# A change to a kernel

A Trainium2 kernel in raw Bass. Each change is traced through the code before it is run; then its result is given, and at the end why.

## The inputs

From the reference program:

~~~python
D_MODEL = 1024
BATCH = 1
SEQ = 512
DEPTH = 1
ATTN_HEAD_DIM = 64
ATTN_WIDTH = D_MODEL // 2
ATTN_HEADS = ATTN_WIDTH // ATTN_HEAD_DIM
GLA_HEADS = 4
GLA_VAL_WIDTH = D_MODEL // 2
GLA_KEY_WIDTH = GLA_VAL_WIDTH // 2
GLA_DK = GLA_KEY_WIDTH // GLA_HEADS
GLA_DV = GLA_VAL_WIDTH // GLA_HEADS
GLA_GATE_RANK = 16
GLA_TAU = 16.0
GLA_CHUNK = 64
MIX_WIDTH = ATTN_WIDTH + GLA_VAL_WIDTH
IN_SPLITS = (ATTN_WIDTH, ATTN_WIDTH, ATTN_WIDTH,
             GLA_KEY_WIDTH, GLA_KEY_WIDTH, GLA_VAL_WIDTH, GLA_VAL_WIDTH, 2 * GLA_GATE_RANK)
IN_WIDTH = sum(IN_SPLITS)
DILATED_BRANCHES = ((128, 1), (512, 4), (2048, 16))
HALF_SPAN = 64
T5_BUCKETS = 32
T5_MAX_DISTANCE = 1024
NEG_INF = -1e30
N_EXPERTS = 32
TOP_K = 4
D_FF = D_MODEL
SWIGLU_LIMIT = 7.0
SWIGLU_ALPHA = 1.702
MOE_BLOCK = 128
NORM_EPS = 1e-5
kernel_name = "hybrid_dilated_attn_gla_moe_encoder"
_drawn_inputs = setup_inputs
def setup_inputs(seed: int = 0) -> dict:
    key = jax.random.key(seed)
    ks = jax.random.split(key, 20)
    f32 = jnp.float32
    nrm = lambda k, shape, s: jax.random.normal(k, shape, f32) * s
    return {
        "x": nrm(ks[0], (BATCH, SEQ, D_MODEL), 1.0),
        "norm1_g": 1.0 + nrm(ks[1], (DEPTH, D_MODEL), 0.02),
        "w_in": nrm(ks[2], (DEPTH, D_MODEL, IN_WIDTH), D_MODEL ** -0.5),
        "rel_bias": nrm(ks[3], (T5_BUCKETS, ATTN_HEADS), 0.5),
        "gla_wg_fwd": nrm(ks[4], (DEPTH, GLA_GATE_RANK, GLA_KEY_WIDTH), GLA_GATE_RANK ** -0.5),
        "gla_bg_fwd": nrm(ks[5], (DEPTH, GLA_KEY_WIDTH), 0.1),
        "gla_wg_bwd": nrm(ks[6], (DEPTH, GLA_GATE_RANK, GLA_KEY_WIDTH), GLA_GATE_RANK ** -0.5),
        "gla_bg_bwd": nrm(ks[7], (DEPTH, GLA_KEY_WIDTH), 0.1),
        "gla_norm_g": 1.0 + nrm(ks[8], (DEPTH, GLA_VAL_WIDTH), 0.02),
        "w_out": nrm(ks[9], (DEPTH, MIX_WIDTH, D_MODEL), MIX_WIDTH ** -0.5),
        "norm2_g": 1.0 + nrm(ks[10], (DEPTH, D_MODEL), 0.02),
        "router_w": nrm(ks[11], (DEPTH, D_MODEL, N_EXPERTS), D_MODEL ** -0.5),
        "router_b": nrm(ks[12], (DEPTH, N_EXPERTS), 0.01),
        "moe_w1": nrm(ks[13], (DEPTH, N_EXPERTS, D_MODEL, 2 * D_FF), D_MODEL ** -0.5),
        "moe_b1": nrm(ks[14], (DEPTH, N_EXPERTS, 2 * D_FF), 0.01),
        "moe_w2": nrm(ks[15], (DEPTH, N_EXPERTS, D_FF, D_MODEL), D_FF ** -0.5),
        "moe_b2": nrm(ks[16], (DEPTH, N_EXPERTS, D_MODEL), 0.01),
        "final_g": 1.0 + nrm(ks[17], (D_MODEL,), 0.02),
    }
def setup_inputs(seed=0):
    import zlib
    import numpy as np
    out = dict(_drawn_inputs(seed))
    spreads = {}
    factors = {'moe_b1': 8.0, 'moe_b2': 8.0, 'final_g': 2.874}
    for name, (base, spread) in spreads.items():
        noise = np.random.default_rng([zlib.crc32(name.encode()), seed]).standard_normal(out[name].shape)
        drawn = base * np.exp(spread * noise) if base else spread * noise
        out[name] = __import__('jax').numpy.asarray(drawn.astype(out[name].dtype))
    for name, factor in factors.items():
        out[name] = (out[name] * factor).astype(out[name].dtype)
    return out
~~~

## The kernel

This version passes the check below. Parts that the changes do not touch are left out, as marked.

~~~python
from contextlib import ExitStack
import numpy as np
import concourse.bass as bass
from concourse import mybir
F32 = mybir.dt.float32
I32 = mybir.dt.int32
U32 = mybir.dt.uint32
ALU = mybir.AluOpType
ACT = mybir.ActivationFunctionType
AX = mybir.AxisListType
P = 128
D, SEQ = 1024, 512
NT, NK = SEQ // P, D // P
# ... lines 14 to 22 left out
E, TOPK, FF = 32, 4, 1024
NF = FF // P
LIMIT, ALPHA = 7.0, 1.702
SLOTS = 96
GR = 32
NG = SLOTS // GR
NJ = P // GR
THR = (SEQ - 1) // SLOTS
MAXO = SEQ * TOPK // (SLOTS + 1)
HALF = (MAXO + 1) // 2
OV_COLS = E * THR
COLS = E + OV_COLS + 1
# ... lines 35 to 37 left out
TW = SEQ + 3 * P
# ... lines 39 to 41 left out
CJ = CTK + NT
CSN = CJ + 1
NCF = CSN + SLOTS
V1, V2, VB, VG, NV = 0, 8, 16, 20, 24
def ranks_of_slots():
    i = np.arange(SLOTS)
    return GR * (i // GR) + 8 * (i % 4) + i % GR // 4
def shape_constants():
# ... lines 50 to 55 left out
    cf[:, CTH:CTK] = SLOTS * np.arange(1, THR + 1)
    cf[:, CTK:CJ] = NJ * (P * np.arange(NT)[None, :] + p[:, None] - PAD)
    cf[:, CJ] = NJ * PAD + p // GR
    cf[:, CSN:NCF] = ranks_of_slots() + 1
# ... lines 60 to 76 left out
    oh[33, 0:SEQ] = NJ * (np.arange(SEQ) - PAD)
# ... lines 78 to 80 left out
def pre_jobs():
    jobs = [(("vec",), "v")]
    def turned_n(t):
        return [(("nT", t, q), "a" if t and q else "v") for q in range(2)]
    jobs += turned_n(0) + turned_n(1) + [(("rel", 0), "v"), (("rel", 1), "a")] + turned_n(2) + turned_n(3)
    jobs += [(("gqk", c), "a") for c in range(4)] + [(("gz",), "v")]
    jobs += [(("aq", c), "a") for c in range(4)] + [(("gate", i), "v") for i in range(4)]
    jobs += [(("ak", c), "a") for c in range(4)]
# ... lines 89 to 92 left out
    for t in range(NT):
        jobs += scores(0, t) + [(("gv", t), "a")]
    jobs += [(("kst", i), "a") for i in range(4)]
    for t in range(NT):
        jobs += scores(1, t) + [(("av", t), "a")] + [(("ds", t, par), "v") for par in ds_halves(t)]
    jobs += turned(0, "vaaa") + turned(1, "vaaa") + scores(2, 0) + [(("pv", 0), "a")]
    jobs += turned(2, "vaaa") + scores(2, 1) + turned(3, "vaaa") + scores(2, 2) + scores(2, 3)
    for t in range(NT):
        jobs += [(("at", t, par), "v") for par in range(2)] + [(("go", t), "v")]
        if t == 0:
            jobs += [(("pv", 1), "a")]
        jobs += scores(3, t) + [(("o", t, par), "a") for par in range(2)]
    jobs += turned(4, "avav") + turned(5, "avav") + turned(6, "avav") + [(("pv", 2), "a")]
    jobs += turned(7, "avav") + [(("pv", 3), "a")]
    jobs += [(("gT", h), "a") for h in range(HG)]
    jobs = [(name, e, j % 8) for j, (name, e) in enumerate(jobs)]
    ring = 0
    late = []
    for t in range(NT):
        if t:
            late += [(("xT", t - 1, 0), "a"), (("xT", t - 1, 1), "v"), (("lg", t - 1), "v")]
        late += [(("wo", t, 0), "v")]
        if t:
            late += [(("rank", t - 1), "v")]
# ... lines 117 to 127 stand in the diff
    ctx = ExitStack()
    def sem(name):
        return ctx.enter_context(nc.semaphore(name))
    SIZE = 53208
    RING = 40960
    mem = ctx.enter_context(nc.sbuf_tensor("mem", [P, SIZE], F32))
    def view(at, *shape, parts=P, dt=F32):
        n = int(np.prod(shape))
        assert at + n <= SIZE
        a = mem[0:parts, at:at + n]
        if dt is not F32:
            a = a.bitcast(dt)
        if len(shape) == 2:
            a = a.rearrange("p (a b) -> p a b", a=shape[0])
        if len(shape) == 3:
            a = a.rearrange("p (a b c) -> p a b c", a=shape[0], b=shape[1])
        if len(shape) == 4:
            a = a.rearrange("p (a b c d) -> p a b c d", a=shape[0], b=shape[1], c=shape[2])
        return a
    W1 = [view(16384 * q, NK, 2 * FF) for q in range(2)]
    W2 = view(32768, NF, D)
# ... lines 149 to 154 left out
    XN = view(o_qk, NT, D)
# ... lines 156 to 170 left out
    WO = view(32768, NK, D)
# ... lines 172 to 179 left out
    G2 = view(take(D), D)
    RHS = [view(take(2 * TOPK * E), TOPK, E, 2) for _ in range(2)]
    ONS = [view(take(TOPK * SLOTS), TOPK, SLOTS) for _ in range(2)]
    OHT = [view(take(TOPK * E), TOPK, E) for _ in range(2)]
    LG = view(take(E), E)
    OHV = view(take(TOPK * E), TOPK, E)
    MSEL = view(take(NT * E), NT, E)
    MSUM = [view(take(E), E) for _ in range(2)]
    JUNK2 = view(take(512), 512)
    FST, RK = view(take(TOPK), TOPK), view(take(1), 1)
    assert at <= o_ks, at
    X = view(RING, NT, D)
    o_l = RING
    HB = view(o_l, NG, 2 * FF // NJ)
    SGM = view(o_l + 1536, NG, FF // NJ)
    ACTV = view(o_l + 2304, NG, FF // NJ)
    YB = view(o_l + 2304, NG, D // NJ)
    ATT = view(o_l + 3072, NG, NF, GR)
    o_t = RING + 4096
# ... lines 199 to 206 stand in the diff
    OH0 = [view(at + 2 * COLS * (t % NG) + 2 * E + SLOTS * (t // NG), SLOTS) for t in range(NT)]
    SEL = [view(at + 2 * COLS * g + 2 * E + 2 * SLOTS, P) for g in range(NG)]
    TAB = view(at, NG, COLS, 2)
    TABI = view(take(2 * NG * COLS), NG, COLS, 2, dt=I32)
    T96 = view(take(2 * E), 2 * E, parts=SLOTS)
    CMP = view(take(E * THR), E, THR)
    NB, BE = view(take(E), E), view(take(E), E)
    PAIR = view(take(HALF), HALF, parts=GR)
    BLK = view(take(2), 2, parts=GR)
# ... lines 216 to 227 stand in the diff
    KEPT, VLK = view(o_t + 4096 - 4, 1), view(o_t + 4096 - 3, NG)
    FAR = view(o_t + 4096 - 8, NG, dt=I32)
    assert at <= o_t + 4 * TW + 2048, at
    at = o_t + 4 * TW + 2048
    o_av = o_t + 4 * TW
    AV = view(o_av, NT, 512)
    MSK = view(o_av, 2, 512)
# ... lines 235 to 238 left out
    G2Q = view(o_zt, D // NJ)
    B1Q, B1T = view(o_wg, 2 * FF // NJ), view(o_zt, 2 * FF // NJ)
    B2Q, B2T = view(o_gz, D // NJ), view(o_t + 1536, D // NJ)
    CF = view(take(NCF), NCF)
# ... lines 243 to 247 left out
    st4 = view(take(NT), NT)
# ... lines 249 to 252 left out
    IXF = view(take(NT * TOPK), NT, TOPK)
    GT = view(take(NT * TOPK), NT, TOPK)
    g4 = view(take(NT), NT)
    RA = view(take(NT * TOPK), NT * TOPK)
# ... lines 257 to 262 left out
    assert at <= SIZE, at
    at = o_ci
    o_pay = take(NT * TOPK * 2)
    PAY, PAYI = view(o_pay, NT, TOPK, 2), view(o_pay, NT, TOPK, 2, dt=I32)
    DST = view(take(NT * TOPK), NT * TOPK, dt=I32)
    OVC = view(take(TOPK * THR), TOPK, THR)
    OV, SA, NO = (view(take(TOPK), TOPK) for _ in range(3))
# ... lines 270 to 272 left out
    assert at <= o_ci + 2 * P, at
    XF = view(0, NT, D)
    FG = view(4096, D)
    JUNKF = view(5120, D)
    OHL, ROW = view(6144, NG, SEQ), view(6144 + NG * SEQ, SEQ)
    def quarters(a):
        return a.rearrange("p (j n) -> p j n", j=NJ)
    ident = CF[:, CI:CI + P]
    ones = CF[:, CO:CO + P]
    above = CF[:, CU:CU + P]
    thr = CF[:, CTH:CTH + THR].unsqueeze(1)
    banks = ctx.enter_context(nc.psum_tensor("banks", [P, 8 * 512], F32))
    bank = [banks[:, 512 * i:512 * (i + 1)] for i in range(8)]
    Y_AT = (banks[:, 1536:1792], banks[:, 1792:2048], banks[:, 2048:2304])
    TOTAL = [banks[:, 2048 * half:2048 * (half + 1)].rearrange("p (j n) -> p j n", j=NJ)[:, :, 256 * q:256 * (q + 1)]
             for half, q in ((1, 0), (1, 1), (0, 0), (0, 1))]
    rel_d = nc.dram_tensor("rel_d", [HA, REL], F32)
    hn_d = nc.dram_tensor("hn_d", [SEQ, D], F32)
    sum_d = nc.dram_tensor("sum_d", [SEQ * NJ, D // NJ], F32)
    tab_d = nc.dram_tensor("tab_d", [SLOTS * OV_COLS, 2], I32)
    jobs = pre_jobs()
    index = {name: j for j, (name, _, _) in enumerate(jobs)}
    emptied, before = [], []
    count, last = {"v": 0, "a": 0}, {}
    for j, (_, e, b) in enumerate(jobs):
# ... lines 298 to 303 left out
    def bank_of(name):
        return bank[jobs[index[name]][2]]
    def wait_empty(eng, *names):
        most = {}
        for n in names:
            j = index[n]
            most[jobs[j][1]] = max(most.get(jobs[j][1], 0), emptied[j])
        for e, v in most.items():
            eng.wait_ge(bank_empty[e], v)
    def wait_full(eng, name):
        eng.wait_ge(bank_full, index[name] + 1)
# ... lines 315 to 334 left out
    s_hx, s_hn, s_hst = sem("x_by_norm2_ready"), sem("h_ready"), [sem(f"h{t}_stored") for t in range(NT)]
# ... lines 336 to 340 left out
    s_w1 = [[sem(f"w1_{'ab'[q]}{k}_loaded") for k in range(NK // 2)] for q in range(2)]
    s_w2 = [sem(f"w2_half{f}_loaded") for f in range(2)]
    s_used = sem("weight_slot_used")
    s_idx, s_gath, s_yst = sem("indices_copied"), sem("tokens_gathered"), sem("y_added")
    s_xt = sem("xt_ready")
    s_sel = sem("spread_loaded")
    s_oh0, s_g2q = sem("first_onehot_ready"), sem("norm2_quarters_loaded")
# ... lines 348 to 350 left out
    s_at, s_yf, s_yn = sem("act_t_ready"), sem("y_full"), sem("y_ready")
    s_b2, s_b2p, s_yb = sem("b2_loaded"), sem("b2_spread"), sem("y_with_b2_ready")
# ... lines 353 to 358 left out
    USES = NK // 2 + 2
    LATE = 3
    STEPS = 9
    N_FULL, N_PAIRS, N_EARLY = 0, 1, 2
# ... lines 363 to 366 left out
    def _(sp):
        def load_x(t):
            sp.dma_start(X[:, t, :], x[t * P:(t + 1) * P, :]).then_inc(s_x[t], 16)
# ... lines 370 to 381 left out
        sp.dma_start(CF[:, P:NCF], const_f[:, P:NCF]).then_inc(s_const, 16)
# ... lines 383 to 391 left out
        sp.dma_start(G2, bass.AP(norm2_g.tensor, 0, [[0, P], [1, D]])).then_inc(s_rw, 16)
        sp.dma_start(RB, bass.AP(router_b.tensor, 0, [[0, P], [1, E]])).then_inc(s_rw, 16)
        sp.dma_start(WO, w_out.rearrange("(k p) n -> p k n", p=P)).then_inc(s_wo, 16)
        def static_w1(q, k, e):
            sp.dma_start(W1[q][:, 2 * k:2 * k + 2, :],
                         w1[e].rearrange("(p k) n -> p k n", k=NK)[:, 2 * k:2 * k + 2, :]).then_inc(s_w1[q][k], 16)
# ... lines 398 to 406 left out
        for j in range(NJ):
            sp.dma_start(G2Q[GR * j:GR * (j + 1), :], bass.AP(norm2_g.tensor, j * (D // NJ), [[0, GR], [1, D // NJ]])).then_inc(s_g2q, 16)
        for g in range(NG):
            sp.dma_start(SEL[g], const_late[:, g * P:(g + 1) * P]).then_inc(s_sel, 16)
        sp.wait_ge(s_tz, 16)
        sp.dma_start(B1Q[::GR, :], b1[0, :].rearrange("(j n) -> j n", j=NJ)).then_inc(s_b1, 16)
        sp.dma_start(B2Q[::GR, :], b2[0, :].rearrange("(j n) -> j n", j=NJ)).then_inc(s_b2, 16)
        rows = sum_d.ap().rearrange("(t p j) n -> t p (j n)", p=P, j=NJ)
        for t in range(NT):
            wait_full(sp, ("wo", t, 1))
            quarter = slice(512 * t, 512 * (t + 1))
            sp.dma_start(W1[1][:, NK - 2:NK, quarter],
                         w1[1].rearrange("(p k) n -> p k n", k=NK)[:, NK - 2:NK, quarter]).then_inc(s_w1[1][NK // 2 - 1], 16)
            if t == NT - 1:
                static_w2(0, 0)
            sp.wait_ge(s_hn, t + 1)
# ... lines 423 to 428 stand in the diff
        sp.wait_ge(s_emap, 3)
        pairs = loaded(sp, N_PAIRS)
        def load_w1(q, k, e):
            sp.dma_start(W1[q][:, 2 * k:2 * k + 2, :],
                         w1[bass.ds(e, 1), :, :].rearrange("e (p k) n -> (e p) k n", k=NK)[:, 2 * k:2 * k + 2, :]
                         ).then_inc(s_w1[q][k], 16)
# ... lines 435 to 438 left out
        def reload(i, q, place):
            e1 = sp.value_load(EMAP[0:1, bass.ds(2 * i + (q + 1), 1)], min_val=0, max_val=E - 1)
            e2 = sp.value_load(EMAP[0:1, bass.ds(2 * i + (q + 2), 1)], min_val=0, max_val=E - 1)
            for k in range(NK // 2 + 1):
                if k == place:
                    for f in range(2):
                        sp.wait_ge(s_used, 2 * USES * i + (USES * q + NK // 2 + f + 1))
                        load_w2(f, e1)
                if k < NK // 2:
                    if k < place:
                        sp.wait_ge(s_used, 2 * USES * i + (USES * q + k + 1))
                    load_w1(q, k, e2)
        early = loaded(sp, N_EARLY)
        with sp.Fori(0, early) as i:
# ... lines 453 to 458 left out
        sp.wait_ge(s_used, 2 * USES * pairs + NK // 2)
        sp.dma_start(ROW, bass.AP(const_rel.tensor, 33 * REL, [[0, P], [1, SEQ]])).then_inc(s_row, 16)
        sp.dma_start(FG, bass.AP(final_g.tensor, 0, [[0, P], [1, D]])).then_inc(s_fg, 16)
        e1 = sp.value_load(EMAP[0:1, bass.ds(2 * pairs + 1, 1)], min_val=0, max_val=E - 1)
        for f in range(2):
            sp.wait_ge(s_used, 2 * USES * pairs + (NK // 2 + f + 1))
# ... lines 465 to 473 left out
    def _(pe):
        done = [0]
        def begin(name):
            j = index[name]
            if before[j] is not None:
                wait_empty(pe, jobs[before[j]][0])
            return bank_of(name)
        def full(name, ins):
            assert index[name] == done[0], (name, jobs[done[0]])
            done[0] += 1
            ins.then_inc(bank_full, 1)
# ... lines 485 to 489 left out
        b = begin(("vec",))
        full(("vec",), pe.transpose(b[:, 0:NV], VRW, ident[0:NV, 0:NV]))
        def turned_n(t):
            pe.wait_ge(s_xn, t + 1)
            for q in range(2):
                b = begin(("nT", t, q))
# ... lines 496 to 498 left out
                full(("nT", t, q), m)
# ... lines 500 to 506 left out
        def features(name, w, c):
            b = begin(name)
            for k in range(NK):
                m = pe.matmul(b[:, :], w[:, k, c * P:(c + 1) * P], NTt[:, k, :], start=k == 0, stop=k == NK - 1)
            full(name, m)
        def tokens(name, w, t):
            b = begin(name)
            for k in range(NK):
                m = pe.matmul(b[:, :], NTt[:, k, t * P:(t + 1) * P], w[:, k, :], start=k == 0, stop=k == NK - 1)
            full(name, m)
# ... lines 517 to 520 left out
        for i in range(2):
            b = begin(("rel", i))
            full(("rel", i), pe.matmul(b[0:HA, :], RX, OH[:, 512 * i:512 * (i + 1)], start=True, stop=True))
# ... lines 524 to 632 left out
        def gla_out(t):
# ... lines 634 to 652 left out
            for par in range(2):
                full(("o", t, par), m[par])
# ... lines 655 to 668 left out
        for h in range(HG):
            b = begin(("gT", h))
# ... lines 671 to 674 left out
            full(("gT", h), m)
# ... lines 676 to 680 left out
        def turned_x(t, q):
            wait_empty(pe, ("wo", t, q))
            b = begin(("xT", t, q))
            for c in range(4):
                k = 4 * q + c
                m = pe.transpose(b[:, c * P:(c + 1) * P], X[:, t, k * P:(k + 1) * P], ident)
            full(("xT", t, q), m)
        def logits(b, t, ks):
            for k in ks:
                m = pe.matmul(b[:, 0:E], HT[t % 2][:, k, :], RWs[:, k, :], start=k == 0, stop=k == NK - 1)
            return m
        def ranks(t):
            pe.wait_ge(s_dt, t + 1)
            b = begin(("rank", t))
            if t:
                pe.matmul(b[:, 0:E], ones, MSUM[t - 2] if t > 1 else MSEL[:, 0, :], start=True, stop=False)
            full(("rank", t), pe.matmul(b[:, 0:E], above, MSEL[:, t, :], start=t == 0, stop=True))
        def first_tokens(t, r):
            if t == 0 and r != 1:
                begin(("x0", r // 2))
            pe.wait_ge(s_oh0, t + 1)
            for j in range(NJ):
                m = pe.matmul(bank_of(("x0", r // 2))[GR * j:GR * (j + 1), (r % 2) * 256:(r % 2) * 256 + 256],
                              OH0[t][:, GR * r:GR * (r + 1)], X[:, t, 256 * j:256 * (j + 1)],
                              start=t == 0 and r != 1, stop=t == NT - 1, skip_group_check=True)
            return m
        tab = bank_of(("tab",))
        def table(t):
            if t == 0:
                begin(("tab",))
            pe.wait_ge(s_rhs, t + 1)
            for a in range(TOPK):
                m = pe.matmul(tab[0:SLOTS, 0:2 * E], ONS[t % 2][:, a, :], RHS[t % 2][:, a, :, :],
                              start=t == 0 and a == 0, stop=t == NT - 1 and a == TOPK - 1)
            return m
        wait_empty(pe, *[("pv", i) for i in range(NP)], *[("gT", h) for h in range(HG)])
        pe.wait_ge(s_wo, 16)
        for t in range(NT):
            b = begin(("wo", t, 0))
            if t == 0:
                m = mixed(b, t, 0, range(NK))
            else:
# ... lines 723 to 726 left out
                wait_empty(pe, ("xT", t - 1, 0), ("xT", t - 1, 1))
                if t == 1:
                    pe.wait_ge(s_rwg, 1)
                full(("lg", t - 1), logits(begin(("lg", t - 1)), t - 1, range(NK)))
                m = mixed(b, t, 0, range(5, NK))
            full(("wo", t, 0), m)
            b = begin(("wo", t, 1))
            if t == 0:
                m = mixed(b, t, 1, range(NK))
            else:
# ... lines 737 to 742 left out
                else:
                    mixed(b, t, 1, range(3, 6))
                table(t - 1).then_inc(s_tabm, 1)
                m = mixed(b, t, 1, range(6, NK))
            full(("wo", t, 1), m)
        u = NT - 1
        b = begin(("lg", u))
# ... lines 750 to 780 stand in the diff
                              W1[q][:, k, 512 * j:512 * (j + 1)], start=k == 0, stop=k == NK - 1)
            return m
        def product(r, f2):
            for c in range(2):
                for j in range(NJ):
                    m = pe.matmul(Y_AT[r][GR * j:GR * (j + 1), :],
                                  ATT[:, r, 2 * f2 + c, :], W2[:, 2 * f2 + c, 256 * j:256 * (j + 1)],
# ... lines 788 to 794 left out
                m = pe.matmul(TOTAL[t][:, j, :], onehot[GR * j:GR * (j + 1), :], YN[GR * j:GR * (j + 1), r, :],
                              start=j in new, stop=stop, skip_group_check=True)
            return m
        def keep(i, q):
            before = NG - 1 if q == 0 else NG
            pe.wait_ge(s_yn, 2 * NG * i + NG * q)
            pe.wait_ge(s_ohk, 2 * NG * i + NG * q)
# ... lines 802 to 812 stand in the diff
                    m = hidden(q, r, k)
                if k % 2:
                    m.then_inc(s_used, 1)
            pe.wait_ge(s_w1[q][NK // 2 - 1], 16 * i + (16 + 16 * (NT - 1) * q))
            for r in range(groups):
                for k in range(NK - LATE, NK):
                    m = hidden(q, r, k)
                    if r == groups - 1 and k % 2 and (groups == NG or k < NK - 1):
                        m.then_inc(s_used, 1)
# ... lines 822 to 828 stand in the diff
                    pe.wait_ge(s_at, 2 * NG * i + (NG * q + r + 1))
                if r == 0:
                    pe.wait_ge(s_w2[f], 32 * i + (16 * q + 16))
                product(r, 2 * f)
                m = product(r, 2 * f + 1)
                if f == 1 and r < NG - 1:
                    m.then_inc(s_yf, 1)
                elif r == groups - 1:
                    m.then_inc(s_used, 1)
# ... lines 838 to 847 stand in the diff
        for b in (5, 6, 7):
            pe.matmul(bank[b], OHK[:, 0, 0:P], CF[:, 0:512], start=True, stop=False, skip_group_check=True)
        with pe.Fori(full_pairs, pairs + 1) as i:
            expert(i, 0, NG, keeping=True)
            expert(i, 1, NG - 1, keeping=True)
        pe.wait_ge(s_yb, 2 * NG * pairs + 2 * NG)
        pe.wait_ge(s_ohl, NG - 1)
        for t in range(NT):
            for r in range(NG - 1):
                if t == 0:
                    pe.wait_ge(s_yn, 2 * NG * pairs + (NG + r + 1))
                m = added_up(t, r, OHL[:, r, t * P:(t + 1) * P], range(NJ), new={0: (0,), 2: range(NJ)}.get(t, ()) if r == 0 else (),
# ... lines 860 to 863 left out
    def _(pool):
# ... lines 865 to 872 left out
        for j in range(NJ):
# ... lines 874 to 887 left out
        pool.dma_start(tab_d.ap().rearrange("(s c) v -> s (c v)", s=SLOTS), B1Q[0:SLOTS, 0:2 * OV_COLS].bitcast(I32)).then_inc(s_tz, 16)
# ... lines 889 to 899 left out
        last_row = pool.to_reg(SEQ * NJ - 1)
        last_entry = pool.to_reg(SLOTS * OV_COLS - 1)
        quarters = hn_d.ap().rearrange("t (j n) -> (t j) n", j=NJ)
        def rows_of(dst, column):
            return pool.tensor_tensor(dst, TABI[:, :, column, 0:1].rearrange("p a b c -> p (a b c)"),
                                      CJI.to_broadcast([P, NG]), ALU.add)
        def gather(column, copied):
# ... lines 907 to 909 left out
            for r in range(NG):
                pool.indirect_dma_start(out=XG[:, r, :], out_offset=None, in_=quarters,
                                        in_offset=bass.IndirectOffsetOnAxis(GI[:, r:r + 1], 0),
                                        bounds_check=last_row, oob_is_err=False).then_inc(s_gath, 16)
        def normed(t):
            for n in range(2):
                half = slice(n * 512, (n + 1) * 512)
                wait_empty(pool, ("wo", t, n))
                pool.tensor_tensor(HN[t % 2][:, half], X[:, t, half], G2[:, half], ALU.mult).then_inc(s_hx, 1)
        def overflow(t):
            pool.wait_ge(s_pay, t + 1)
            hold(NG + 1 + t)
            for a in range(TOPK):
                pool.indirect_dma_start(out=tab_d.ap(), out_offset=bass.IndirectOffsetOnAxis(DST[:, TOPK * t + a:TOPK * t + a + 1], 0),
# ... lines 924 to 929 left out
        pool.wait_ge(s_hst[0], 16)
        normed(2)
        overflow(1)
        pool.wait_ge(s_hst[1], 16)
# ... lines 934 to 936 left out
        pool.wait_ge(s_hst[2], 16)
        pool.wait_ge(s_hst[3], 16)
        pool.wait_ge(s_tabr, 1)
        pool.wait_ge(s_xt, NG)
        gather(slice(1, 2), 2)
        overflow(3)
        pool.wait_ge(s_ov, 16 * NT * TOPK)
        for j in range(NJ):
            pool.dma_start(TABI[GR * j:GR * (j + 1), :, E:COLS - 1, :],
                           tab_d.ap().rearrange("(g i c) v -> i g c v", g=NG, i=GR)).then_inc(s_ovl, 16)
        pool.wait_ge(s_ovl, 16 * NJ)
# ... lines 948 to 950 left out
        full_pairs = loaded(pool, N_FULL)
        pairs = loaded(pool, N_PAIRS)
        pool.memset(OHK, 0.0).then_inc(s_ohz, 1)
        pool.tensor_scalar(KEPT, CF[:, CJ:CJ + 1], NJ * PAD + 0.5, float(NJ * KEPT_T), ALU.is_ge, ALU.mult).then_inc(s_ohz, 1)
        pool.wait_ge(s_ohz, 2)
        pool.wait_ge(s_rowk, 16)
        def rows_added(g, keeping):
            column = pool.value_load(CMAP[0:1, bass.ds(g, 1)], min_val=0, max_val=COLS - 1)
            pool.tensor_copy(GTC, TAB[:, :, bass.ds(column, 1), 1:2].rearrange("p a b c -> p (a b c)")).then_inc(s_gc, 1)
            rows_of(SI, bass.ds(column, 1)).then_inc(s_si, 1 if keeping else 4)
            if keeping:
                pool.tensor_copy(VLK, TABI[:, :, bass.ds(column, 1), 0:1].rearrange("p a b c -> p (a b c)")).then_inc(s_si, 1)
            column = pool.value_load(CMAP[0:1, bass.ds(g + 2, 1)], min_val=0, max_val=COLS - 1)
            pool.wait_ge(s_xt, NG * g + 2 * NG)
            gather(bass.ds(column, 1), g + 3)
            if keeping:
                pool.wait_ge(s_si, 4 * g + 2)
                hold(NG + 1)
# ... lines 969 to 975 stand in the diff
            else:
                pool.memset(FAR, 0).then_inc(s_ohk, NG)
            pool.wait_ge(s_si, 4 * g + 4)
            for r in range(NG):
                pool.wait_ge(s_yn, NG * g + r + 1)
                hold(r)
# ... lines 982 to 984 left out
            if keeping:
                pool.wait_ge(s_ohk, NG * g + NG)
            pool.wait_ge(s_yst, 48 * g + 48)
        with pool.Fori(0, 2 * full_pairs) as g:
            rows_added(g, False)
        with pool.Fori(2 * full_pairs, 2 * pairs + 1) as g:
# ... lines 991 to 996 left out
        for r in range(NG - 1):
            pool.tensor_scalar(OHL[:, r, :], ROW, VL[:, r:r + 1], None, ALU.is_equal).then_inc(s_ohl, 1)
    @block.scalar
    def _(act):
        def emptied_by(ins):
            ins.then_inc(bank_empty["a"], 1)
        def plain(name, dst, scale=1.0):
            wait_full(act, name)
            emptied_by(act.activation(dst, bank_of(name)[:, :], ACT.Copy, scale=scale))
        def by_tiles(name, k, scale=1.0):
            wait_full(act, name)
            emptied_by(act.activation(MIX[:, k // 4, :, k % 4, :], bank_of(name)[:, :].rearrange("p (t b) -> p t b", t=NT), ACT.Copy,
                                      scale=scale))
        def mean_root(t, done):
            act.wait_ge(s_sq, done)
            act.activation(st4[:, t:t + 1], st4[:, t:t + 1], ACT.Sqrt, bias=EPSt, scale=1.0 / D).then_inc(s_sd, 1)
# ... lines 1013 to 1020 left out
        def squared_x(t):
            act.wait_ge(s_x[t], 16)
            act.activation(JUNK, X[:, t, :], ACT.Square, accum_out=st4[:, t:t + 1]).then_inc(s_sq, 1)
            mean_root(t, t + 1)
        def turned_n(t):
            wait_empty(act, ("vec",))
            wait_full(act, ("nT", t, 1))
            for c in range(4):
                k = 4 + c
                ins = act.activation(NTt[:, k, t * P:(t + 1) * P], bank_of(("nT", t, 1))[:, c * P:(c + 1) * P], ACT.Copy,
                                     scale=VT[:, V1 + k:V1 + k + 1])
            emptied_by(ins)
# ... lines 1033 to 1036 left out
        emptied_by(act.activation(RELF[:, 512:1024], bank_of(("rel", 1))[0:HA, :], ACT.Copy))
# ... lines 1038 to 1047 left out
        def bias_rows(h):
            act.dma_start(TB[:, h % 4, :], bass.AP(rel_d, h * REL, [[1, P], [1, TW]])).then_inc(s_tb[h % 4], 16)
# ... lines 1050 to 1111 left out
        for t in range(NT):
            wait_full(act, ("go", t))
            act.activation(GO[:, t, :], bank_of(("go", t))[:, :], ACT.Sigmoid).then_inc(s_sig0, 1)
# ... lines 1115 to 1135 left out
        def turned_x(t):
            wait_full(act, ("xT", t, 0))
# ... lines 1138 to 1142 left out
        for t in range(NT):
# ... lines 1144 to 1155 left out
            act.activation(HN[t % 2], HN[t % 2], ACT.Copy, scale=st4[:, t:t + 1]).then_inc(s_hn, 1)
# ... lines 1157 to 1162 left out
        with act.Fori(0, 2 * pairs + 2) as g:
            following = act.value_load(EMAP[0:1, bass.ds(g + 1, 1)], min_val=0, max_val=E - 1)
            act.wait_ge(s_b1p, g + 1)
            act.dma_start(B1Q[::GR, :], b1[bass.ds(following, 1), :].rearrange("e (j n) -> (e j) n", j=NJ)).then_inc(s_b1, 16)
            act.wait_ge(s_b2p, g + 1)
            act.dma_start(B2Q[::GR, :], b2[bass.ds(following, 1), :].rearrange("e (j n) -> (e j) n", j=NJ)).then_inc(s_b2, 16)
# ... lines 1169 to 1172 left out
            for r in range(NG):
                act.wait_ge(s_yb, NG * g + r + 1)
                act.activation(YN[:, r, :], YB[:, r, :], ACT.Copy, scale=GTC[:, r:r + 1]).then_inc(s_yn, 1)
        act.activation(DUM[:, 2:3], DUM[:, 1:2], ACT.Sqrt)
        for t in range(NT):
            act.wait_ge(s_tot, t + 1)
            act.activation(JUNKF, XF[:, t, :], ACT.Square, accum_out=st4[:, t:t + 1]).then_inc(s_sq, 1)
            mean_root(t, NT + 2 * NT + t + 1)
    @block.vector
    def _(v):
        chain = [0]
        def link(ins):
            chain[0] += 1
            ins.then_inc(ch_v, 1)
            v.wait_ge(ch_v, chain[0])
        def emptied_by(ins):
            ins.then_inc(bank_empty["v"], 1)
# ... lines 1190 to 1193 left out
        def normalized(t):
            v.wait_ge(s_sd, t + 1)
            link(v.reciprocal(st4[:, t:t + 1], st4[:, t:t + 1]))
            v.tensor_scalar(XN[:, t, :], X[:, t, :], st4[:, t:t + 1], None, ALU.mult).then_inc(s_xn, 1)
# ... lines 1198 to 1264 left out
        def states(i):
# ... lines 1266 to 1270 left out
            for q, n in enumerate(order):
# ... lines 1272 to 1275 left out
                else:
                    ins = v.scalar_tensor_tensor(ST[:, i, to, :], ST[:, i, n, :], EG[:, i, n:n + 1], add,
# ... lines 1278 to 1309 left out
        def masked(t):
            for par in range(2):
# ... lines 1312 to 1314 left out
                for fc in range(2):
                    ins = v.copy_predicated(
                        AB[:, 2 * (t % 2) + par, fc * 256:(fc + 1) * 256].rearrange("p (d c) -> p d c", d=2), mask,
                        bank_of(("at", t, par))[:, fc * 256:(fc + 1) * 256].rearrange("p (d c) -> p d c", d=2))
                    if fc == 0:
                        link(ins)
                emptied_by(ins)
        def gla_squares(t):
            wait_empty(v, ("o", t, 1))
            link(v.tensor_tensor(SQT, OS[t], OS[t], ALU.mult))
            link(v.tensor_reduce(st16[:, t, :], SQT.rearrange("p (h e) -> p h e", h=HG), AX.X, ALU.add))
        v.wait_ge(s_zero, 1)
        v.wait_ge(s_const, 32)
        for t in range(NT):
# ... lines 1329 to 1332 left out
            emptied_by(v.tensor_tensor(GO[:, t, :], GO[:, t, :], bank_of(("go", t))[:, :], ALU.mult))
# ... lines 1334 to 1336 left out
        def gated(t):
            o3 = OS[t].rearrange("p (h e) -> p h e", h=HG)
            link(v.tensor_tensor(o3, o3, bcast(st16[:, t, :], DV), ALU.mult))
# ... lines 1340 to 1348 left out
        link(v.reciprocal(st16, st16))
# ... lines 1350 to 1356 left out
        io = CF[:, CIO:CIO + E]
        after_slots = CF[:, CSN:CSN + SLOTS].unsqueeze(1).to_broadcast([P, TOPK, SLOTS])
        v.tensor_copy(EMAP[:, 0:4], CF[0:1, CIO:CIO + 4]).then_inc(ch_v, 1)
        v.tensor_copy(CMAP[:, 0:4], CF[0:1, CIO:CIO + 4]).then_inc(ch_v, 1)
        v.tensor_copy(CJI, CF[:, CJ:CJ + 1]).then_inc(ch_v, 1)
        chain[0] += 3
        def added(t, n):
            wait_full(v, ("wo", t, n))
            emptied_by(v.tensor_tensor(X[:, t, n * 512:(n + 1) * 512], bank_of(("wo", t, n))[:, :],
                                       X[:, t, n * 512:(n + 1) * 512], ALU.add))
        def variance(t):
            v.wait_ge(s_sq, NT + 2 * t + 2)
            v.tensor_scalar(st4[:, t:t + 1], ssq[:, t, 0:1], ssq[:, t, 1:2], 1.0 / D, ALU.add, ALU.mult).then_inc(s_var, 1)
        def inverse(t):
            v.wait_ge(s_sd, NT + 2 + t)
            v.reciprocal(st4[:, t:t + 1], st4[:, t:t + 1]).then_inc(s_rs, 1)
        def turned_x(t):
            wait_full(v, ("xT", t, 1))
            emptied_by(v.tensor_copy(HT[t % 2][:, 4:8, :], bank_of(("xT", t, 1))[:, :].rearrange("p (a b) -> p a b", b=P)))
        def top4(t):
            wait_full(v, ("lg", t))
            v.wait_ge(s_rs, t + 1)
            emptied_by(v.scalar_tensor_tensor(LG, bank_of(("lg", t))[:, 0:E], st4[:, t:t + 1], RB,
                                              ALU.mult, ALU.add))
            wait_empty(v, ("lg", t))
            link(v.max(MX[:, t, :], LG))
            link(v.max_index(IX[:, t, :], MX[:, t, :], LG))
            link(v.tensor_copy(IXF[:, t, :], IX[:, t, 0:TOPK]))
            link(v.tensor_tensor(OHT[t % 2], bcast(IXF[:, t, :], E), io.unsqueeze(1).to_broadcast([P, TOPK, E]),
                                 ALU.is_equal))
            v.tensor_reduce(MSEL[:, t, :], OHT[t % 2].rearrange("p k e -> p e k"), AX.X, ALU.add).then_inc(s_dt, 1)
            v.tensor_scalar(GT[:, t, :], MX[:, t, 0:TOPK], MX[:, t, 0:1], None, ALU.subtract).then_inc(s_exg, 1)
# ... lines 1389 to 1406 stand in the diff
            v.tensor_tensor(RHS[t % 2][:, :, :, 1], OHT[t % 2], bcast(GT[:, t, :], E), ALU.mult).then_inc(s_rhs, 1)
        def overflowing(t):
            if 0 < t < NT - 1:
                link(v.tensor_tensor(MSUM[t - 1], MSUM[0] if t > 1 else MSEL[:, 0, :], MSEL[:, t, :], ALU.add))
            rank = RA[:, TOPK * t:TOPK * (t + 1)]
            v.tensor_copy(PAYI[:, t, :, 0], CF[:, CTK + t:CTK + t + 1].to_broadcast([P, TOPK])).then_inc(ch_v, 1)
            v.tensor_copy(PAY[:, t, :, 1], GT[:, t, :]).then_inc(ch_v, 1)
            chain[0] += 2
            link(v.tensor_tensor(OVC, bcast(rank, THR), thr.to_broadcast([P, TOPK, THR]), ALU.is_ge))
            link(v.tensor_reduce(OV, OVC, AX.X, ALU.add))
            link(v.scalar_tensor_tensor(SA, rank, float(OV_COLS), IXF[:, t, :], ALU.mult, ALU.add))
            link(v.scalar_tensor_tensor(SA, OV, float(E - SLOTS * OV_COLS), SA, ALU.mult, ALU.add))
            link(v.tensor_scalar(NO, OV, 0.0, 1.0e6, ALU.is_equal, ALU.mult))
            v.scalar_tensor_tensor(DST[:, TOPK * t:TOPK * (t + 1)], SA, -float(E), NO, ALU.add, ALU.add).then_inc(s_pay, 1)
        for t in range(NT):
            if t:
                turned_x(t - 1)
# ... lines 1424 to 1430 stand in the diff
            if t < NT - 1:
                inverse(t)
        u = NT - 1
# ... lines 1434 to 1447 stand in the diff
            chain[0] += len(some)
            v.wait_ge(ch_v, chain[0])
        def wide(a, n):
            return a.unsqueeze(1).to_broadcast([GR, 2, n])
        n_rest = E - 4
        rest = n_rest // 2
        wait_empty(v, ("total",))
        linked(v.tensor_reduce(NB, CMP, AX.X, ALU.add),
# ... lines 1456 to 1459 left out
        linked(v.tensor_scalar(PAIR, CF[0:GR, CIO:CIO + HALF], 2.0, BE[0:GR, E - 1:E], ALU.mult, ALU.is_lt))
        linked(v.tensor_reduce(PN, PAIR, AX.X, ALU.add))
        v.tensor_scalar(PAIRS[:, N_FULL:N_FULL + 1], FULL[0:1, :], PN[0:1, 0:1], 2.0, ALU.add, ALU.add).then_inc(s_emap, 1)
        wait_full(v, ("tab",))
        emptied_by(v.tensor_copy(T96, bank_of(("tab",))[0:SLOTS, 0:2 * E]))
        linked(v.tensor_scalar(BLK[:, 0:1], CF[0:GR, CTK:CTK + 1], 1.0 / NJ, float(PAD - 4), ALU.mult, ALU.add),
               v.tensor_scalar(BLK[:, 1:2], CF[0:GR, CTK:CTK + 1], 1.0 / NJ, float(PAD - 4 + GR), ALU.mult, ALU.add),
               v.tensor_scalar(PNE, PN, float(E // 2 - 1), None, ALU.add),
               v.tensor_scalar(PNL, PN, float(E // 2 - 3), None, ALU.add),
               v.scalar_tensor_tensor(FEW, CF[0:GR, CIO:CIO + n_rest], some, NTH, ALU.add, ALU.subtract))
        v.tensor_scalar(PAIRS[:, N_EARLY:N_EARLY + 1], FULL[0:1, :], float(rest), PNL[0:1, 0:1],
# ... lines 1471 to 1486 stand in the diff
        emptied_by(v.tensor_copy(TAB[:, :, 0:E, 1], rows[:, :, :, 1]))
        overflowing(u)
        linked(v.tensor_scalar(FULL2, FULL, 2.0, None, ALU.mult),
               v.tensor_scalar(FIRST, FULL, float(rest), None, ALU.add),
               v.tensor_scalar(SHIFT, FULL, 2.0, float(1 - 2 * rest), ALU.mult, ALU.add),
               v.scalar_tensor_tensor(DIF, NTH, -1.0, FEW, ALU.add, ALU.subtract),
               v.tensor_tensor(OVE, wide(BE[0:GR, :], E), BLK.unsqueeze(2).to_broadcast([GR, 2, E]), ALU.is_le))
        linked(v.tensor_tensor(DIF, DIF, MANY, ALU.mult),
               v.tensor_reduce(OF, OVE, AX.X, ALU.add))
# ... lines 1496 to 1498 left out
        linked(v.tensor_scalar(REST, BLK, PN2, None, ALU.subtract),
# ... lines 1500 to 1502 left out
               v.tensor_reduce(OM, OVE, AX.X, ALU.add))
# ... lines 1504 to 1508 left out
        linked(v.tensor_tensor(WHO, wide(ORD, n_rest), REST.unsqueeze(2).to_broadcast([GR, 2, n_rest]), ALU.is_equal),
               v.scalar_tensor_tensor(OM, OM, float(E), OU, ALU.add, ALU.add),
               v.tensor_tensor(OF, OF, USED, ALU.mult))
        linked(v.tensor_tensor(WHO, WHO, wide(CF[0:GR, CIO + 4:CIO + E], n_rest), ALU.mult),
               v.tensor_scalar(OM, OM, float(COLS - 1), float(1 - COLS), ALU.min, ALU.add))
        linked(v.tensor_reduce(REST, WHO, AX.X, ALU.add), v.tensor_tensor(OM, OM, USED, ALU.mult))
        linked(v.tensor_scalar(UNKNOWN, REST, 0.0, None, ALU.is_equal),
# ... lines 1516 to 1533 left out
        with v.Fori(0, 2 * pairs + 2) as g:
# ... lines 1535 to 1540 left out
            def clamp(r):
                if r < NG - 1:
                    v.wait_ge(s_hf, 2 * g + r + 1)
                else:
                    v.wait_ge(s_used, USES * g + NK // 2)
# ... lines 1546 to 1562 left out
            tokens_turned()
# ... lines 1564 to 1566 left out
            v.tensor_tensor(YB[:, 0:2, :], bank[3].rearrange("p (r n) -> p r n", r=2),
                            B2T.unsqueeze(1).to_broadcast([P, 2, D // NJ]), ALU.add).then_inc(s_yb, 2)
            v.wait_ge(s_used, USES * g + USES)
            v.wait_ge(s_at, NG * g + NG)
            v.tensor_tensor(YB[:, 2, :], Y_AT[2], B2T, ALU.add).then_inc(s_yb, 1)
            v.wait_ge(s_yb, NG * g + NG)
            v.tensor_copy(DUM[:, 0:1], DUM[:, 1:2])
            v.stream_shuffle(B2T, B2Q, [0] * GR).then_inc(s_b2p, 1)
            assert steps[0] == STEPS
        def final_norm(t):
            v.wait_ge(s_sd, 2 * NT + 2 + t)
            v.reciprocal(st4[:, t:t + 1], st4[:, t:t + 1]).then_inc(s_sum, 1)
            v.wait_ge(s_sum, t + 1)
            v.scalar_tensor_tensor(XF[:, t, :], XF[:, t, :], st4[:, t:t + 1], FG, ALU.mult, ALU.mult).then_inc(s_fin, 1)
        def total(t):
# ... lines 1582 to 1616 left out
~~~

## The check

Each version is built for the chip and then run in the instruction-level simulator with its race detector on. The run must end, and the outputs must be finite and agree with the reference within bounds. A version can fail by a data race, a semaphore race, a deadlock, NaN or inf, wrong values, a read of memory that it has not written, or a refusal by the build. The simulator fills memory that was never written with NaN and refuses most reads of bytes that still belong to an earlier tile.

## Change 1, to the kernel above

~~~diff
--- before.py
+++ after.py
@@ -117,11 +117,12 @@
         if t == NT - 1:
             late += [(("xT", t, 0), "a")]
         late += [(("wo", t, 1), "v")]
-    late += [(("xT", NT - 1, 1), "v"), (("lg", NT - 1), "v"), (("rank", NT - 1), "v"), (("total",), "v")]
+    late += [(("xT", NT - 1, 1), "v"), (("lg", NT - 1), "v"), (("rank", NT - 1), "v")]
     for name, e in late:
         jobs.append((name, e, ring % 7))
         ring += 1
-    jobs += [(("tab",), "v", 7)] + [(name, "v", (ring + n) % 7) for n, name in enumerate((("x0", 0), ("x0", 1), ("rep",)))]
+    jobs += [(name, "v", (ring + n) % 7) for n, name in enumerate((("x0", 0), ("x0", 1), ("total",)))]
+    jobs += [(("tab",), "v", 7), (("rep",), "v", (ring + 3) % 7)]
     return jobs
 def encoder_block(nc, x, norm1_g, norm2_g, bg_f, bg_b, gla_g, w_in, rel_bias, wg_f, wg_b, w_out, router_w, router_b,
                   w1, b1, w2, b2, final_g, const_f, const_late, const_i, const_rel, out):
@@ -199,8 +200,8 @@
     TB = view(o_t, 4, TW)
     JUNK = view(o_t, D)
     ABS = [view(o_t + 512 * q, 2, 2, P) for q in range(2)]
-    HN = [view(o_t + D * q, D) for q in range(2)]
-    HT = [view(o_t + 2048 + NK * P * q, NK, P) for q in range(2)]
+    HN = [view(o_t + 2048 + D * q, D) for q in range(2)]
+    HT = [view(o_t + NK * P * q, NK, P) for q in range(2)]
     XG = view(o_t, NG, D // NJ)
     XT = view(o_t + 768, NG, NK, GR)
     at = o_t + 4096
@@ -216,12 +217,12 @@
     PN, PN2, PNE, PNL, FULL, FULL2, FIRST, SHIFT = (view(take(1), 1, parts=GR) for _ in range(8))
     REST, OF, OM, OU, UNKNOWN, USED = (view(take(2), 2, parts=GR) for _ in range(6))
     YN = view(o_t + 2048, NG, D // NJ)
-    z = o_t + 2816
+    z = o_t + 2048
     MANY, NTH, FEW, DIF, ORD = (view(z + E * n, E - 4, parts=GR) for n in range(5))
     WHO = view(z + 160, 2, E - 4, parts=GR)
     OVE = view(z + 224, 2, E, parts=GR)
     COLS_IN, ROWS_OUT = view(z + 288, 4, GR, parts=GR), view(z + 416, 4, GR, parts=GR)
-    assert z + 544 <= o_t + 4 * TW
+    assert z + 544 <= o_t + 3072
     KEPT_T = 2 * P
     OHK = view(o_t + 2816, NG, KEPT_T)
     ROWK = view(o_t + 2816 + NG * KEPT_T, KEPT_T)
@@ -423,6 +424,7 @@
             sp.dma_start(hn_d[t * P:(t + 1) * P, :], HN[t % 2]).then_inc(s_hst[t], 16)
             sp.dma_start(rows[t], X[:, t, :]).then_inc(s_acc0, 16)
         static_w2(1, 0)
+        wait_full(sp, ("x0", 1))
         wait_full(sp, ("tab",))
         static_w1(1, 2, 1)
         sp.dma_start(ROWK, bass.AP(const_rel.tensor, 33 * REL, [[0, P], [1, KEPT_T]])).then_inc(s_rowk, 16)
@@ -750,31 +752,29 @@
         wait_empty(pe, ("xT", u, 0))
         logits(b, u, range(0, 4))
         turned_x(u, 1)
+        first_tokens(0, 0)
+        first_tokens(0, 1)
         wait_empty(pe, ("xT", u, 1))
         full(("lg", u), logits(b, u, range(4, NK)))
+        first_tokens(0, 2)
         for r in range(NG):
-            first_tokens(0, r)
-        first_tokens(1, 0)
+            first_tokens(1, r)
         ranks(u)
+        for r in range(NG):
+            first_tokens(2, r)
+        first_tokens(u, 0)
+        for r in range(1, NG):
+            full(("x0", r // 2), first_tokens(u, r))
         b = begin(("total",))
         pe.matmul(b[:, 0:E], ones, MSUM[u - 2], start=True, stop=False)
         full(("total",), pe.matmul(b[:, 0:E], ones, MSEL[:, u, :], start=False, stop=True))
-        first_tokens(1, 1)
-        first_tokens(1, 2)
-        first_tokens(2, 0)
-        first_tokens(2, 1)
-        full(("tab",), table(u))
-        first_tokens(2, 2)
-        first_tokens(u, 0)
-        for r in range(1, NG):
-            full(("x0", r // 2), first_tokens(u, r))
-        b = begin(("rep",))
-        wait_empty(pe, ("tab",))
-        pe.wait_ge(s_sel, 16 * NG)
-        for g in range(NG):
-            m = pe.matmul(b[:, g * 2 * E:(g + 1) * 2 * E], SEL[g][0:SLOTS, :], T96, start=True, stop=True)
-        full(("rep",), m)
-        assert done[0] == len(jobs)
+        def spread():
+            b = begin(("rep",))
+            wait_empty(pe, ("tab",))
+            pe.wait_ge(s_sel, 16 * NG)
+            for g in range(NG):
+                m = pe.matmul(b[:, g * 2 * E:(g + 1) * 2 * E], SEL[g][0:SLOTS, :], T96, start=True, stop=True)
+            full(("rep",), m)
         def hidden(q, r, k):
             for j in range(NJ):
                 m = pe.matmul(bank[r][GR * j:GR * (j + 1), :], XT[:, r, k, :],
@@ -802,11 +802,27 @@
             for r in range(before):
                 for t in range(2):
                     added_up(t, r, OHK[:, r, t * P:(t + 1) * P], range(1, NJ))
-        def expert(i, q, groups, keeping=False):
-            pe.wait_ge(s_xt, 2 * NG * i + (NG * q + NG))
-            for k in range(NK - LATE):
-                if keeping and k == 2:
-                    keep(i, q)
+        def first_parts():
+            pe.wait_ge(s_w1[0][0], 16)
+            for r in range(NG):
+                pe.wait_ge(s_xt, r + 1)
+                for k in range(2):
+                    m = hidden(0, r, k)
+                if r == 1:
+                    full(("tab",), table(u))
+            m.then_inc(s_used, 1)
+            pe.wait_ge(s_w1[0][1], 16)
+            for k in range(2, 4):
+                for r in range(NG):
+                    m = hidden(0, r, k)
+                if k == 2:
+                    spread()
+            m.then_inc(s_used, 1)
+            assert done[0] == len(jobs)
+        def expert(i, q, groups, begun=0, keeping=False):
+            if not begun:
+                pe.wait_ge(s_xt, 2 * NG * i + (NG * q + NG))
+            for k in range(begun, NK - LATE):
                 if k % 2 == 0:
                     pe.wait_ge(s_w1[q][k // 2], 16 * i + 16)
                 for r in range(groups):
@@ -822,7 +838,10 @@
                 if r < NG - 1:
                     m.then_inc(s_hf, 1)
             if groups < NG:
+                pe.wait_ge(s_yb, 2 * NG * i + NG * q)
                 also().then_inc(s_used, 1)
+            if keeping:
+                keep(i, q)
             for r, f in (((0, 0), (1, 0), (0, 1), (2, 0), (1, 1), (2, 1)) if groups == NG else
                          ((0, 0), (1, 0), (0, 1), (1, 1))):
                 if f == 0:
@@ -838,10 +857,13 @@
             if groups < NG:
                 also().then_inc(s_used, 1)
                 pe.wait_ge(s_at, 2 * NG * i + (NG * q + NG))
+        first_parts()
+        expert(0, 0, NG, begun=4)
+        expert(0, 1, NG)
         pe.wait_ge(s_emap, 3)
         full_pairs = loaded(pe, N_FULL)
         pairs = loaded(pe, N_PAIRS)
-        with pe.Fori(0, full_pairs) as i:
+        with pe.Fori(1, full_pairs) as i:
             expert(i, 0, NG)
             expert(i, 1, NG)
         pe.wait_ge(s_ohz, 1)
@@ -969,7 +991,7 @@
                 pool.tensor_scalar(FAR, SI, KEPT, 1.0e6, ALU.is_lt, ALU.mult).then_inc(s_si, 1)
                 pool.wait_ge(s_si, 4 * g + 3)
                 pool.tensor_tensor(SI, SI, FAR, ALU.add).then_inc(s_si, 1)
-                pool.wait_ge(s_used, USES * g + 2)
+                pool.wait_ge(s_used, USES * g + NK // 2 + 1)
                 hold(NG + 2)
                 for r in range(NG):
                     pool.tensor_scalar(OHK[:, r, :], ROWK, VLK[:, r:r + 1], None, ALU.is_equal).then_inc(s_ohk, 1)
@@ -1389,18 +1411,19 @@
             if t >= 2:
                 v.wait_ge(s_tabm, t - 1)
             v.tensor_scalar(RHS[t % 2][:, :, :, 0], OHT[t % 2], CF[:, CTK + t:CTK + t + 1], None, ALU.mult)
+        def first_slots(t):
+            wait_full(v, ("rank", t))
+            link(v.scalar_tensor_tensor(RK, bank_of(("rank", t))[:, 0:1], 1.0, MSEL[:, t, 0:1], ALU.add, ALU.mult))
+            v.tensor_scalar(OH0[t], CF[:, CSN:CSN + SLOTS], RK, st4[:, t:t + 1],
+                            ALU.is_equal, ALU.mult).then_inc(s_oh0, 1)
         def slotted(t):
-            wait_full(v, ("rank", t))
             emptied_by(v.tensor_tensor(OHV, OHT[t % 2],
                                        bank_of(("rank", t))[:, 0:E].unsqueeze(1).to_broadcast([P, TOPK, E]), ALU.mult))
             wait_empty(v, ("rank", t))
             link(v.tensor_reduce(RA[:, TOPK * t:TOPK * (t + 1)], OHV, AX.X, ALU.add))
-            link(v.scalar_tensor_tensor(FST, RA[:, TOPK * t:TOPK * (t + 1)], 1.0, OHT[t % 2][:, :, 0], ALU.add, ALU.mult))
-            link(v.tensor_reduce(RK, FST, AX.X, ALU.add))
-            v.tensor_scalar(OH0[t], CF[:, CSN:CSN + SLOTS], RK, st4[:, t:t + 1],
-                            ALU.is_equal, ALU.mult).then_inc(s_oh0, 1)
             link(v.scalar_tensor_tensor(ONS[t % 2], bcast(RA[:, TOPK * t:TOPK * (t + 1)], SLOTS), 1.0, after_slots,
                                         ALU.add, ALU.is_equal))
+        def weighted(t):
             v.wait_ge(s_exr, t + 1)
             link(v.reciprocal(g4[:, t:t + 1], g4[:, t:t + 1]))
             link(v.tensor_scalar(GT[:, t, :], GT[:, t, :], g4[:, t:t + 1], None, ALU.mult))
@@ -1424,7 +1447,9 @@
                 top4(t - 1)
             added(t, 0)
             if t:
+                first_slots(t - 1)
                 slotted(t - 1)
+                weighted(t - 1)
                 overflowing(t - 1)
             added(t, 1)
             variance(t)
@@ -1434,14 +1459,30 @@
         turned_x(u)
         inverse(u)
         top4(u)
+        first_slots(u)
         slotted(u)
+        def token_turned(r):
+            v.transpose(XT[:, r, :, :], XG[:, r, :].rearrange("p (i k) -> p k i", k=NK)).then_inc(s_xt, 1)
+        def tokens_turned():
+            for r in range(NG):
+                token_turned(r)
+        v.wait_ge(s_g2q, 16 * NJ)
+        wait_full(v, ("x0", 0))
+        emptied_by(v.tensor_tensor(XG[:, 0:2, :], bank_of(("x0", 0))[:, :].rearrange("p (r n) -> p r n", r=2),
+                                   G2Q.unsqueeze(1).to_broadcast([P, 2, D // NJ]), ALU.mult))
+        wait_empty(v, ("x0", 0))
+        token_turned(0)
+        token_turned(1)
+        wait_full(v, ("x0", 1))
+        emptied_by(v.tensor_tensor(XG[:, 2, :], bank_of(("x0", 1))[:, 0:D // NJ], G2Q, ALU.mult))
+        wait_empty(v, ("x0", 1))
+        token_turned(2)
+        weighted(u)
+        v.wait_ge(s_hst[NT - 2], 16)
         wait_full(v, ("total",))
         v.tensor_scalar(MANY, bank_of(("total",))[0:GR, 4:E], float(2 * GR), None, ALU.is_gt).then_inc(ch_v, 1)
         chain[0] += 1
         emptied_by(v.tensor_tensor(CMP, bcast(bank_of(("total",))[:, 0:E], THR), thr.to_broadcast([P, E, THR]), ALU.is_gt))
-        def tokens_turned():
-            for r in range(NG):
-                v.transpose(XT[:, r, :, :], XG[:, r, :].rearrange("p (i k) -> p k i", k=NK)).then_inc(s_xt, 1)
         def linked(*some):
             for ins in some:
                 ins.then_inc(ch_v, 1)
@@ -1471,16 +1512,6 @@
                         ALU.is_equal, ALU.add).then_inc(s_emap, 1)
         v.tensor_scalar(PAIRS[:, N_PAIRS:N_PAIRS + 1], FULL[0:1, :], float(rest), PNE[0:1, 0:1],
                         ALU.is_equal, ALU.add).then_inc(s_emap, 1)
-        v.wait_ge(s_g2q, 16 * NJ)
-        v.wait_ge(s_hst[NT - 2], 16)
-        v.wait_ge(s_hst[NT - 1], 16)
-        wait_full(v, ("x0", 0))
-        emptied_by(v.tensor_tensor(XG[:, 0:2, :], bank_of(("x0", 0))[:, :].rearrange("p (r n) -> p r n", r=2),
-                                   G2Q.unsqueeze(1).to_broadcast([P, 2, D // NJ]), ALU.mult))
-        wait_full(v, ("x0", 1))
-        emptied_by(v.tensor_tensor(XG[:, 2, :], bank_of(("x0", 1))[:, 0:D // NJ], G2Q, ALU.mult))
-        wait_empty(v, ("x0", 1))
-        tokens_turned()
         wait_full(v, ("rep",))
         rows = bank_of(("rep",))[:, 0:NG * 2 * E].rearrange("p (g e v) -> p g e v", g=NG, v=2)
         v.tensor_copy(TABI[:, :, 0:E, 0], rows[:, :, :, 0]).then_inc(s_tabr, 1)
~~~

### Trace

1. Hunks in order.
- `pre_jobs`: `total` moves behind `x0`; `tab` stays on bank 7.
- `HN` goes to o_t+2048..4096 and `HT` to o_t..2048, swapping places.
- `z` drops from o_t+2816 to o_t+2048.
- sp: adds `wait_full(sp, ("x0", 1))`.
- PE tail: `first_tokens` reordered, `spread()` made a function.
- `first_parts`, `expert(..., begun)`; pair 0 is peeled and the loop starts at 1.
- `keep` moves behind the hidden products; an `s_yb` wait precedes `also()`.
- Pool's OHK wait becomes `USES * g + NK // 2 + 1`.
- v: `first_slots` and `weighted` split from `slotted`; `x0` and the transposes come earlier; the wait on `s_hst[NT - 1]` goes.

2. Banks. `late` holds 2+6+6+7 = 21 names, then xT(3,1) bank 0, lg3 bank 1, rank3 bank 2. With ring = 24, x0 takes banks 3 and 4, total 5, rep 27%7 = 6, tab 7. Earlier owners are wo(3,0) on 3, rank2 on 4, xT(3,0) on 5 and wo(3,1) on 6; `begin` waits for each. PE fulls run xT(3,1), lg3, rank3, x0 0, x0 1, total, tab, rep, which is the job order, so the asserts hold. v empties them in the same order, so the counter stays correct.

3. x0 accumulation. `start=t == 0 and r != 1`: r=0 clears bank 3 in each quadrant, r=1 finds clear bits and overwrites columns 256..511, r=2 clears bank 4. The PSUM page of the Trainium skill gives that rule for `first_mm`. Nothing else starts in banks 3 or 4 before t=3 ends. Sums stay right.

4. Does `first_slots` give the same rank? Old: the sum over k of (RA+1)·OHT[k,0]; only expert 0's choice counts, giving (rank[:,0]+1)·MSEL[:,0]. Equal. One PSUM input only, which is legal. `MSEL` comes from an unlinked v instruction with `s_dt`; `ranks` waits `s_dt` and `first_slots` waits for rank full, so the read is ordered. `RK` is linked before `OH0`.

5. Can PE and v block each other? v: top4(3) → rank → first_slots(3) → x0 → three transposes → weighted(3) → total → tab → rep. PE: x0, total, `hidden` after `s_xt` 1 and 2, then `table(u)` on `s_rhs` 4, then `s_xt` 3, then `spread` after tab is emptied. v reaches `s_xt` 3 and `weighted` without needing tab. No cycle.

6. Do the early `hidden` products hit live banks? Banks 0, 1, 2 last held xT(3,1), lg3, rank3. `slotted` has `wait_empty(v, ("rank", t))`, top4 has the lg one, PE waited on xT itself; `s_xt` follows them. Clear.

7. `s_used` for expert 0. `first_parts` adds two (k=1, k=3). With begun=4, k=4 adds none; the late part adds at k=5 and k=7: four. The two product increments make USES = 6. As before. The skip of pair 0 needs full_pairs ≥ 2: N_FULL is FULL + PN + 2.0, so it is at least 2 for nonnegative counts; how FULL is formed is left out.

8. `keep` and OHK. Pool overwrites OHK after `s_used` 6g+5. For groups == NG the fifth increment is product (2,0), after `keep`. For groups = 2: k=1,3,5 give three, `also` four, product (1,0) five, also after `keep`. The overwrite cannot pass the reads. Neither product needs pool's OHK of g, so no deadlock appears.

9. XG at o_t..768 and XT at 768..1536 now lie over HT. HT[0] was last read by logits(2), HT[1] by logits(3); top4(3) waits for lg3. Ordered. B2T at o_t+1536 is also in HT[1], closed the same way.

10. `z`: 2048..2592 lies in HN[0], last stored at t=2. `v.wait_ge(s_hst[NT - 2], 16)` stands before the first write, MANY. YN shares those bytes but act writes it only after `s_yb`, from v's later loop. Closed.

11. HN[1] now is o_t+3072..4096. Who else lives there? The later users: OHK is 2816..3584, ROWK 2816+768 = 3584..3840, FAR 4088, KEPT 4092, VLK 4093..4095. Pool writes OHK, KEPT, VLK and FAR after `pool.wait_ge(s_hst[3], 16)`. That leaves ROWK, which sp loads by DMA.

12. sp's order: t=3 issues `sp.dma_start(hn_d[t * P:(t + 1) * P, :], HN[t % 2]).then_inc(s_hst[t], 16)`, reading HN[1]; then `rows[3]`, `static_w2(1, 0)`, `wait_full` for x0 and tab, `static_w1(1, 2, 1)`, then `sp.dma_start(ROWK, ...)`, writing 3584..3840. Does any wait imply `s_hst[3]`? tab full needs `table(u)`, which needs `s_rhs` 4 from `weighted(u)`, which needs `s_exr` and GT: router values. `hidden` before it needs XT, which comes from X through x0, not from HN. v waits only for `s_hst[2]`, and that after `weighted`. Pool's wait on `s_hst[3]` feeds its gather, which tab does not need. The body of `static_w2` is left out; it is also called before the t=3 store is issued.

13. Was this safe before? Formerly 3072..4096 was HT[1], read by PE for lg3, and tab full came behind lg3 on PE. The tab wait protected ROWK then; after the swap it no longer covers the last user of the bytes. So the DMA read of HN[1] and the DMA write of ROWK have no semaphore between them.

14. Does the shared sp queue order them? The DMA page of the Trainium skill says two DMAs through the same engine are not ordered, and the completion semaphore is the ordering an author has. It does grant that when a later descriptor completes, an earlier one on that queue of the same engine has finished reading. Both transfers span 128 partitions, so the silicon would probably read the old bytes first; a checker that goes by semaphores sees an unordered pair. The finding depends on that.

15. Other effects of the lost `s_hst[NT - 1]` wait: HB and ATT overwrite X; the `s_acc0` wait is not in the printed lines, and the old wait was for the t=3 `hn_d` store and did not cover the t=3 X store, issued after it.

16. Weighing: banks, counts, values and slot reuse hold. The one open place is ROWK written over HN[1] while the t=3 store may still read it, present on every schedule as a missing order. Forecast: a data race on those bytes, unless queue order is accepted.

Verdict before the run: it fails with a data race (chance of passing: 30 in 100).

### Result

The version passed the check. It also gave the right result on a Trainium2 chip.

## Why change 1 passed

A near version failed with a data race:

~~~text
PsumBankConflict: PSUM bank conflict (core 0): PE WRITE(banks) and the earlier DVE READ(banks) both use PSUM bank 4, partitions 0-31, and nothing orders them: the earlier instruction is DVE instruction #718 and engine PE is only synchronized with DVE instructions through #715.
Prior Instruction I-4811 : DVE TensorTensor wait:S[act_t_ready]>=R[DVE_tmp_4779] out=[dt.float32@mem_set+43776:[[53208, 128], [1, 256]]] in=[dt.float32@banks_set+2048:[[4096, 128], [1, 256]], dt.float32@mem_set+46592:[[53208, 128], [1, 256]]] op=AluOpType.add  update:S[y_with_b2_ready]++1
[cut]
~~~

From that version to this one:

~~~diff
--- before.py
+++ after.py
@@ -839,4 +839,5 @@
                     m.then_inc(s_hf, 1)
             if groups < NG:
+                pe.wait_ge(s_yb, 2 * NG * i + NG * q)
                 also().then_inc(s_used, 1)
             if keeping:
~~~

The riskiest edit moves `keep(i, q)` behind the hidden products and behind `also()`. `keep` opens with `pe.wait_ge(s_yn, 2 * NG * i + NG * q)`. ACT raises `s_yn` only after `s_yb`, so while `keep` ran at k == 2, that wait also ordered `also()` after VectorE's reads of the previous expert's Y banks. The move takes this cover away.

The new `pe.wait_ge(s_yb, 2 * NG * i + NG * q)` gives it back. VectorE adds 2 + 1 = NG to `s_yb` per expert, so this count is met only once the previous expert's last add, `v.tensor_tensor(YB[:, 2, :], Y_AT[2], B2T, ALU.add).then_inc(s_yb, 1)`, has finished.

The near version lacks only that line. Its message names DVE TensorTensor I-4811 reading `banks_set+2048`, which is `Y_AT[2]` at the start of bank 4, and updating `y_with_b2_ready`, which is `s_yb`. The PE write is not named; it is likely the one in `also()`, whose body is not printed. The message states the rule broken: PE and DVE use one bank and the same partitions with nothing ordering them. The PSUM page of the Trainium skill says hardware reports such overlap as an error.

The trace in hindsight. Step 14, carried into step 16, went wrong: "a checker that goes by semaphores sees an unordered pair". It assumed how the checker treats two DMAs of one queue, against the DMA page's grant, which the step itself quoted, that an earlier descriptor has finished reading when a later one on that engine's queue completes. Here the earlier DMA only reads HN[1] and the later one writes ROWK. The run reported no race there; likely queue order was accepted, though no message says so. Step 13's "no semaphore between them" does not by itself make a race.

The place that mattered was never tested. Step 1 listed "an `s_yb` wait precedes `also()`", and step 8 counted `also()` in `s_used` but did not ask what the moved `keep` had been ordering. `Y_AT[2]` at 2048 starts bank 4, and the `s_yn` wait stands first in `keep`, which formerly ran before `also()`. `keep` itself adds only `range(1, NJ)` of `TOTAL`, which is banks 5 to 7, so the printed lines show the lost wait but not the write to bank 4. The bank and `s_used` counts in steps 2, 7 and 8 recount correctly.

To carry over. When a block that begins with a semaphore wait is moved later on an engine, check each instruction it used to precede for PSUM banks that only that wait protected. For a later DMA write over an earlier DMA's source on one queue, weigh the read-completion rule before calling a race.
